# A change to a kernel

A Trainium2 kernel in raw Bass. Each change is traced through the code before it is run; then its result is given, and at the end why.

## The inputs

From the reference program:

~~~python
D_MODEL = 1024
BATCH = 1
SEQ = 512
DEPTH = 1
CTX_LEN = 256
GRID_W = 64
A_HEADS = 4
A_DK = 128
A_DV = 128
A_KW = A_HEADS * A_DK
A_VW = A_HEADS * A_DV
A_CHUNK = 64
B_WIDTH = 512
HYENA_ORDER = 2
HYENA_SHORT = 3
HYENA_EMB = 33
HYENA_BANDS = (HYENA_EMB - 1) // 2
HYENA_FFN = 64
HYENA_FAST_DECAY = 0.3
HYENA_SLOW_DECAY = 1.5
HYENA_TARGET = 1e-2
HYENA_SHIFT = 0.05
HYENA_L1_EPS = 1e-6
D_FF = 2816
N_MOD = 9
RMS_EPS = 1e-6
COL_V = 0
COL_FFW = COL_V + A_VW
COL_FBW = COL_FFW + A_KW
COL_Q = COL_FBW + A_KW
COL_G = COL_Q + A_KW
COL_HY = COL_G + A_VW
COL_MERGE = COL_HY + 3 * B_WIDTH
IN_COLS = COL_MERGE + 2 * D_MODEL
DEPTH_2 = 2
D_MIX = D_MODEL
HEAD_DIM = 64
CONV_CH = D_MIX // 4
CONV_K = 3
ATT_HEADS = D_MIX // 2 // HEAD_DIM
ATT_KV_HEADS = 2
ATT_GROUP = ATT_HEADS // ATT_KV_HEADS
WINDOW = 128
BLOCK = 128
GLA_HEADS = D_MIX // 4 // HEAD_DIM
GLA_DK = HEAD_DIM
GLA_DV = HEAD_DIM
GLA_RANK = 16
GLA_NORMALIZER = 16.0
GLA_CHUNK = 32
N_MOD_2 = 6
ROPE_BASE = 10000.0
def setup_inputs(seed=0):
    out = dict(first_inputs(seed))
    for name, value in second_inputs(seed + 1).items():
        if name != "x":
            out[name + "_2"] = value
    return out
def setup_inputs(seed=0):
    import zlib
    import numpy as np
    out = dict(_drawn_inputs(seed))
    spreads = {}
    factors = {'ctx': 8.0,
     'c_ctx': 8.0,
     'mod_b': 2.809,
     'hgrn_lb_logits': 8.0,
     'hyena_conv_b': 6.863,
     'hyena_freq1': 5.181,
     'hyena_freq2': 7.065,
     'b_mod_2': 2.707,
     'norm1_g_2': 3.669,
     'norm2_g_2': 18.112,
     'attn_sink_2': 64.0,
     'gla_gate_b_2': 5.022,
     'gla_norm_g_2': 37.866,
     'final_norm_g_2': 21.373}
    for name, (base, spread) in spreads.items():
        noise = np.random.default_rng([zlib.crc32(name.encode()), seed]).standard_normal(out[name].shape)
        drawn = base * np.exp(spread * noise) if base else spread * noise
        out[name] = __import__('jax').numpy.asarray(drawn.astype(out[name].dtype))
    for name, factor in factors.items():
        out[name] = (out[name] * factor).astype(out[name].dtype)
    return out
~~~

## The kernel

This version passes the check below. Parts that the changes do not touch are left out, as marked.

~~~python
import itertools
from contextlib import ExitStack
from contextlib import contextmanager
import numpy as np
import concourse.bass as bass
from concourse import mybir
ALU = mybir.AluOpType
ACT = mybir.ActivationFunctionType
AX = mybir.AxisListType
F32 = mybir.dt.float32
F32R = mybir.dt.float32r
U8 = mybir.dt.uint8
I32 = mybir.dt.int32
P = 128
D = 1024
KC = D // P
NX = 512
NCTX = 256
NT = NX + NCTX
# ... lines 20 to 22 left out
F_THIRDS = (8, 8, 6)
# ... lines 24 to 38 left out
VEC_AT = {}
# ... lines 40 to 44 left out
class Tally:
# ... lines 46 to 48 left out
    def now(self, name, more=0, share=1):
        base = self.n.get(name, 0) // share + more
        per = self.per.get(name, 0) // share
        return self.i * per + base if self.i is not None and per else base
    def passed(self, name, count=1):
        self.n[name] = self.n.get(name, 0) + count
    def next(self, name, count=1):
        self.passed(name, count)
        return self.now(name)
    @contextmanager
    def turns(self, i, turns, **per):
        before = dict(self.n)
# ... lines 61 to 68 left out
    def take(self, kind):
        self.passed(kind)
        return (self.n[kind] - 1) % 2
    def place(self, kind, back=0):
        return (self.n.get(kind, 0) - back) % 2
    def free(self, kind, back=0):
        return self.read(kind, back, 1)
    def read(self, kind, back=1, more=2):
        base = (self.n.get(kind, 0) - back) // 2 + more
        per = self.per.get(kind, 0) // 2
        return self.i * per + base if self.i is not None and per else base
# ... lines 80 to 96 left out
def build(nc, ins, out):
# ... lines 98 to 100 left out
    with ExitStack() as ctx:
        def at(name, shape, words, dt=F32, parts=P):
            t = nc.alloc_sbuf_tensor_at(name, [parts, *shape], dt, offset=base + 4 * words)
            return t
        def fixed(name, shape, dt=F32, parts=P):
            return at(name, shape, A[name], dt, parts)
        def arena(name, shape, words, dt=F32, parts=P):
# ... lines 108 to 110 left out
        ident, ones, rot = (fixed(n, [P]) for n in ("ident", "ones", "rot"))
# ... lines 112 to 119 left out
        hgv = fixed("hgv", [KC, 2])
        lb = fixed("lb", [4, 8])
        small = fixed("small", [64])
# ... lines 123 to 130 left out
        H = fixed("H", [KC, NT])
# ... lines 132 to 139 left out
        rstd = arena("rstd", [NT], 18 * NT)
# ... lines 141 to 143 left out
        tile_squares = (arena("sq_tile", [1, NT], 15360), arena("ssq_tile", [NT], 16128))
# ... lines 145 to 236 left out
        ps = ctx.enter_context(nc.psum_tensor("ps", [P, 4, 1024], F32))
        cb_wide = ps[:, 0:2, :]
        def gslot(s):
            return ps[:, s, :]
# ... lines 241 to 246 left out
        def mslot(s):
            return ps[:, 2 + s, :]
# ... lines 249 to 253 left out
        def vec(name, i=0, n=1):
            a, _ = VEC_AT[name]
            return vecs[:, a + i:a + i + n]
        def semaphore(name):
            return ctx.enter_context(nc.semaphore(name))
# ... lines 259 to 261 left out
        misc_done = semaphore("misc_done")
        dve_step = semaphore("dve_step")
        act_step = semaphore("act_step")
# ... lines 265 to 272 left out
        sq_ready = semaphore("sq_ready")
        ssq_step = semaphore("ssq_step")
        both_ready = semaphore("both_ready")
        both_step = semaphore("both_step")
# ... lines 277 to 282 stand in the diff
        hhi_ready = semaphore("hhi_ready")
        hid_ready = semaphore("hid_ready")
        arg_ready = semaphore("arg_ready")
# ... lines 286 to 315 left out
        y_ready = semaphore("y_ready")
# ... lines 317 to 333 left out
        exp_ready = semaphore("exp_ready")
# ... lines 335 to 344 left out
        slot_free = [semaphore(f"slot_free{s}") for s in range(2)]
        misc_free = [semaphore(f"misc_free{s}") for s in range(2)]
# ... lines 347 to 351 left out
        def pe_tile(pe, tally, groups, order=None, half_done=None):
# ... lines 353 to 355 left out
            for gi, blocks in enumerate(groups):
                slot = tally.take("group")
                pe.wait_ge(slot_free[slot], tally.free("group", 1))
# ... lines 359 to 371 left out
        def pe_pair(pe, tally, steps, spans, order):
# ... lines 373 to 377 left out
            for k, t in itertools.product(range(steps), range(2)):
                if k == 0:
                    pe.wait_ge(tile_lo, tally.now("tile_used", t + 1))
                    pe.wait_ge(slot_free[slots[t]], frees[t])
# ... lines 382 to 394 left out
        def pe_x_step(pe, tally, k, with_ctx):
            s = tile_slot(tally)
            if k == 0:
                pe.wait_ge(tile_lo, tally.now("tile_used", 1))
                pe.wait_ge(slot_free[tally.place("group")], tally.free("group"))
            slot = tally.place("group")
# ... lines 401 to 432 left out
        def pe_x_tiles(pe, tally, count, with_ctx, order=None, spans=x_spans):
            for n in range(count):
                pe_tile(pe, tally, [[(k, spans(k, with_ctx)) for k in range(KC)]], order if n == 0 else None)
        def split_tile(act, tally):
            ahead = tally.n["tile_used"] - 1 + RING
            if tally.i is None and ahead >= n_tiles:
                return
            s = ahead % RING
            want = 16 * (ahead // RAW + 1)
            if tally.i is not None:
                want = tally.i * (16 * tally.per["tile_used"] // RAW) + want
            act.wait_ge(tile_used, tally.now("tile_used"))
            act.wait_ge(landed[s % RAW], want)
            act.activation(wr_hi[:, s, :], raw[:, s % RAW, :], ACT.Copy).then_inc(tile_hi, 1)
            act.wait_ge(tile_hi, tally.next("tile_hi"))
        def dve_low_tile(dve, tally):
            ahead = tally.n["tile_used"] - 1 + RING
            if tally.i is None and ahead >= n_tiles:
                return
            s = tally.n.get("tile_hi", 0) % RING
            dve.wait_ge(tile_hi, tally.next("tile_hi"))
            dve.tensor_tensor(wr_lo[:, s, :], raw[:, s % RAW, :], wr_hi[:, s, :], ALU.subtract).then_inc(tile_lo, 1)
        def act_proj(act, tally, dst, n, func=ACT.Copy, done=None):
            tally.passed("tile_used")
            slot = tally.take("group")
            act.wait_ge(tile_used, tally.now("tile_used"))
            pieces = dst if isinstance(dst, list) else [(dst, 0, n)]
            for pi, (o, a, b) in enumerate(pieces):
                ins = act.activation(o, gslot(slot)[:, a:b], func)
                if pi < len(pieces) - 1:
                    ins.then_inc(act_step, 1)
                    act.wait_ge(act_step, tally.next("act_step"))
                else:
                    ins.then_inc(slot_free[slot], 1)
                    act.wait_ge(slot_free[slot], tally.read("group"))
            split_tile(act, tally)
        def skip_tiles(tally, tiles, groups=None):
            tally.passed("tile_used", tiles)
            tally.passed("group", tiles if groups is None else groups)
# ... lines 472 to 485 left out
        def dve_mod_products(dve, tally, tile, factors, sums, vectors, product):
            for v in range(vectors):
                ins = dve.tensor_tensor_reduce(out=product, in0=tile, in1=factors[:, v, :],
                                               scale=1.0, scalar=0.0, op0=ALU.mult, op1=ALU.add,
# ... lines 490 to 501 left out
        def pe_token_sums(pe, tally, squares, columns):
            place = tally.place("misc_done")
            pe.wait_ge(misc_free[place], tally.free("misc_done"))
# ... lines 505 to 513 left out
        def pe_spread(pe, tally, first, n, groups=1):
            place = tally.place("misc_done")
            pe.wait_ge(misc_free[place], tally.free("misc_done"))
# ... lines 517 to 525 left out
        def pe_square_sums(pe, tally, squares, n, step=(ssq_step, "ssq_step"), ready=(sq_ready, "sq_ready")):
            pe.wait_ge(step[0], tally.next(step[1], KC))
            place = tally.place("misc_done")
            pe.wait_ge(misc_free[place], tally.free("misc_done"))
            m = mslot(place)
            spans = ((0, NX), (NX, NT))[:2 if n == NT else 1]
            for a, b in spans:
                pe.matmul(m[:, a:b], ones[:, :], squares[1][:, a:b], start=True, stop=False)
            pe.wait_ge(ready[0], tally.next(ready[1], KC))
            for a, b in spans:
                last = pe.matmul(m[:, a:b], ones[:, :], squares[0][:, 0, a:b],
                                 start=False, stop=True)
            last.then_inc(misc_done, 1)
            tally.passed("misc_done")
        def act_inverse(act, tally, dst, columns, width, done):
            ms = tally.take("misc_done")
            act.wait_ge(misc_done, tally.now("misc_done"))
            act.activation(dst, mslot(ms)[:, 0:columns], ACT.Ln, bias=small[:, 48:49], scale=1.0 / width
                           ).then_inc(misc_free[ms], 1)
            act.wait_ge(misc_free[ms], tally.read("misc_done"))
# ... lines 546 to 554 stand in the diff
                tally.passed("both_ready")
                return
            dve.wait_ge(both_ready, tally.next("both_ready"))
            ssq = both_squares[1]
            dve.tensor_tensor(ssq[:, :], ssq[:, :], both_squares[0][:, 0, :], ALU.add).then_inc(both_step, 1)
            dve.wait_ge(both_step, tally.next("both_step"))
        def dve_sum_start(dve, tally, squares, n):
            dve.memset(squares[1][:, 0:n], 0.0).then_inc(ssq_step, 1)
# ... lines 563 to 569 stand in the diff
            dve.tensor_tensor(ssq[:, 0:n], ssq[:, 0:n], squares[0][:, place, 0:n], ALU.add).then_inc(ssq_step, 1)
            dve.wait_ge(ssq_step, tally.next("ssq_step"))
        def act_both_square(act, tally, m):
            act.wait_ge(both_step, tally.next("both_step"))
            act.activation(both_squares[0][:, 0, 0:NX], H[:, m, 0:NX], ACT.Square, scale=lrs32[:, m:m + 1]
                           ).then_inc(act_step, 1)
            act.wait_ge(act_step, tally.next("act_step"))
            act.activation(both_squares[0][:, 0, NX:NT], H[:, m, NX:NT], ACT.Square).then_inc(both_ready, 1)
            act.wait_ge(both_ready, tally.next("both_ready"))
        def act_gain(act, tally):
            act.activation(lrs32[:, 0:KC], vec("final_w", 0, KC), ACT.Square).then_inc(act_step, 1)
            act.wait_ge(act_step, tally.next("act_step"))
            act.activation(lrs32[:, 0:KC], lrs32[:, 0:KC], ACT.Ln, bias=small[:, 48:49]).then_inc(act_step, 1)
            act.wait_ge(act_step, tally.next("act_step"))
            act.activation(lrs32[:, 0:KC], lrs32[:, 0:KC], ACT.Exp, scale=0.5).then_inc(act_step, 1)
            act.wait_ge(act_step, tally.next("act_step"))
        def norm_out(part, m, ffn):
            if ffn:
                return xa[part][:, m, :, 0:NX // 2], xa[part][:, m, :, NX // 2:NT // 2]
            return in_two(xx[part][:, m, :]), in_two(xc[part][:, m, :])
        def act_norm(act, tally, with_ctx, shift=0, final=False, both=False, ffn=False):
            n = NT if with_ctx else NX
            if both:
                ms = tally.take("misc_done")
                act.wait_ge(misc_done, tally.now("misc_done"))
                act.activation(rstd[:, 0:NX], mslot(ms)[:, 0:NX], ACT.Ln, bias=small[:, 49:50], scale=1.0 / D
                               ).then_inc(act_step, 1)
                act.wait_ge(act_step, tally.next("act_step"))
                act.activation(rstd[:, NX:NT], mslot(ms)[:, NX:NT], ACT.Ln, bias=small[:, 48:49], scale=1.0 / D
                               ).then_inc(misc_free[ms], 1)
                act.wait_ge(misc_free[ms], tally.read("misc_done"))
# ... lines 601 to 607 stand in the diff
                act.wait_ge(xt_ready, tally.next("xt_ready"))
                dst, dst_ctx = norm_out(0, m, ffn)
                ins = act.activation(dst, in_two(xt[:, m % 2, 0:NX]), ACT.Identity,
                                     bias=mods[:, 8 * shift + m, 0:1])
                if with_ctx:
                    ins.then_inc(act_step, 1)
                    act.wait_ge(act_step, tally.next("act_step"))
                    act.wait_ge(xt_ready, tally.next("xt_ready"))
                    ins = act.activation(dst_ctx, in_two(xt[:, m % 2, NX:NT]), ACT.Identity,
                                         bias=mods[:, 8 * shift + m, 1:2])
                ins.then_inc(xhi_ready, 1)
                act.wait_ge(xhi_ready, tally.next("xhi_ready"))
# ... lines 620 to 631 stand in the diff
                    ).then_inc(dve_step, 1)
                dve.wait_ge(dve_step, tally.next("dve_step"))
                if gain is not None:
                    dve.tensor_tensor(scv[:, :, :], scv[:, :, :],
                                      gain.unsqueeze(2).broadcast_to([P, KC, 2]), ALU.mult).then_inc(dve_step, 1)
                    dve.wait_ge(dve_step, tally.next("dve_step"))
            if both:
                dve.tensor_tensor(scv[:, :, 0], scv[:, :, 0], vec("final_w", 0, KC), ALU.mult).then_inc(dve_step, 1)
# ... lines 640 to 647 stand in the diff
                dst, dst_ctx = norm_out(1, m, ffn)
                ins = dve.scalar_tensor_tensor(out=dst, in0=in_two(xt[:, m % 2, 0:NX]),
                                               scalar=mods[:, 8 * shift + m, 0:1], in1=high,
                                               op0=ALU.add, op1=ALU.subtract)
                if with_ctx:
                    ins = dve.scalar_tensor_tensor(out=dst_ctx, in0=in_two(xt[:, m % 2, NX:NT]),
                                                   scalar=mods[:, 8 * shift + m, 1:2], in1=high_ctx,
# ... lines 655 to 657 left out
            for m in range(KC):
                if final is not None:
                    dve.scalar_tensor_tensor(out=H[:, m, 0:n], in0=H[:, m, 0:n], scalar=final[:, m:m + 1],
# ... lines 661 to 671 stand in the diff
                ins.then_inc(xt_ready, 1)
# ... lines 673 to 678 stand in the diff
                dve.wait_ge(final_ready, tally.now("final_ready"))
            if both:
                tally.take("misc_done")
        def dve_block_end(dve, tally):
            dve.wait_ge(both_root, tally.next("both_root"))
            for m in range(KC):
                dve.scalar_tensor_tensor(out=H[:, m, 0:NX], in0=H[:, m, 0:NX], scalar=vec("final_w", m),
# ... lines 686 to 688 left out
        def pe_ffn(pe, tally, with_ctx):
            x_before = tally.n.get("x_ready", 0)
            tally.passed("x_ready", KC)
            for third, F in enumerate(F_THIRDS):
# ... lines 693 to 698 left out
                before = tally.n.get("hid_ready", 0)
                tally.passed("hid_ready", F)
                with pe.Fori(0, 2) as i, tally.turns(i, 2, tile_used=4, group=4):
                    for q in range(4):
                        pe_tile(pe, tally, [[(k, hid_spans(k, with_ctx)) for k in range(F)]],
                                (hid_ready, before) if q == 0 else None)
        def act_ffn(act, tally, with_ctx, both=False):
            n = NT if with_ctx else NX
            for third, F in enumerate(F_THIRDS):
                with act.Fori(0, F // 2) as i, tally.turns(i, F // 2, tile_used=4, group=4, tile_hi=4, hhi_ready=2):
                    for q in range(2):
                        tally.passed("tile_used")
                        slot = tally.take("group")
                        act.wait_ge(slot_free[tally.place("group", 4)], tally.read("group", 4))
                        act.wait_ge(tile_used, tally.now("tile_used"))
                        act.activation(parts(ff_gate[:, q, :], with_ctx), gparts(slot, with_ctx), ACT.Silu).then_inc(slot_free[slot], 1)
                        act.wait_ge(slot_free[slot], tally.read("group"))
                        split_tile(act, tally)
                        tally.passed("tile_used")
                        tally.take("group")
                        act.wait_ge(slot_free[tally.place("group", 1)], tally.read("group", 1))
                        act.activation(hid[0][:, bass.ds(i * 2 + q, 1), 0:n], ff_raw[:, q:q + 1, 0:n],
                                       ACT.Copy).then_inc(hhi_ready, 1)
                        act.wait_ge(hhi_ready, tally.next("hhi_ready"))
                        split_tile(act, tally)
                final_third = third == len(F_THIRDS) - 1
                if final_third:
                    act.preload_act_table_set(LOG_EXP)
                if both and final_third:
                    act_gain(act, tally)
                    act.wait_ge(ctx2_landed, 16)
# ... lines 730 to 739 stand in the diff
                            skip_tiles(tally, 1)
                            split_tile(act, tally)
        def dve_ffn(dve, tally, with_ctx, gate, factor, plan=None, both=False):
            n = NT if with_ctx else NX
            bias, m0, loops, which = plan or (0, 0, (0,) * 6, 0)
            if plan is not None:
                dve.wait_ge(cb_ready, which + 1)
            for third, F in enumerate(F_THIRDS):
                vectors = loops[2 * third]
                with dve.Fori(0, F // 2) as i, tally.turns(i, F // 2, tile_used=4, group=4, hhi_ready=2, hid_ready=2, tile_hi=4,
                                                           mod_used=4 if vectors else 0, dve_step=4 * vectors - 3 if vectors else 0):
                    for q in range(2):
# ... lines 752 to 755 left out
                        slot = tally.take("group")
                        dve.wait_ge(slot_free[tally.place("group", 2)], tally.read("group", 2))
                        dve.wait_ge(tile_used, tally.now("tile_used"))
                        dve.tensor_tensor(parts(ff_raw[:, q, :], with_ctx), gparts(slot, with_ctx),
                                          parts(ff_gate[:, q, :], with_ctx), ALU.mult).then_inc(slot_free[slot], 1)
                        dve.wait_ge(slot_free[slot], tally.read("group"))
                        dve_low_tile(dve, tally)
# ... lines 763 to 765 left out
                        dve.tensor_tensor(hid[1][:, bass.ds(i * 2 + q, 1), 0:n], ff_raw[:, q:q + 1, 0:n],
                                          hid[0][:, bass.ds(i * 2 + q, 1), 0:n], ALU.subtract).then_inc(hid_ready, 1)
                        dve.wait_ge(hid_ready, tally.next("hid_ready"))
                        dve_low_tile(dve, tally)
                    if vectors:
                        dve_mod_bias(dve, tally, bias, i * 4 + m0, vectors)
                m0 += 2 * F if vectors else 0
                if third == 0:
                    dve.tensor_scalar(hgv[:, :, :], mods[:, 8 * gate:8 * gate + 8, :], factor, None, ALU.mult
# ... lines 775 to 777 left out
                final_third = third == len(F_THIRDS) - 1
                def residual(m, q):
                    if vectors:
                        dve_mod_tile(dve, tally, q, vectors, mslot(0))
# ... lines 782 to 788 stand in the diff
                    dve_sum_start(dve, tally, tile_squares, n)
                    if both:
                        dve.memset(both_squares[1][:, :], 0.0).then_inc(both_step, 1)
                        dve.wait_ge(both_step, tally.next("both_step"))
                    for m in range(KC):
                        residual(m, m % 4)
# ... lines 795 to 801 stand in the diff
                    with dve.Fori(0, 2) as i, tally.turns(i, 2, tile_used=4, group=4, mod_used=4 if vectors else 0,
                                                          tile_hi=4, dve_step=4 * vectors - 3 if vectors else 0):
                        for q in range(4):
                            residual(i * 4 + q, q)
# ... lines 806 to 822 stand in the diff
            return ap.rearrange("p (n h b) -> p n h b", h=2, b=b)
        def chunks(ap):
            return ap.rearrange("p (c t) -> p c t", t=CH)
# ... lines 826 to 836 left out
        def pe_unit_head(pe, tally, U):
            pe.wait_ge(ke_ready, tally.next("ke_ready"))
            place = tally.place("misc_done")
            pe.wait_ge(misc_free[place], tally.free("misc_done"))
# ... lines 841 to 846 left out
        def pe_unit(pe, tally, U, q, k, vt, nsub, toks, ktok_ready, ahead, head):
# ... lines 848 to 850 left out
            if nsub == 1:
                place = tally.place("misc_done")
                pe.wait_ge(misc_free[place], tally.free("misc_done"))
# ... lines 854 to 861 left out
            pe.wait_ge(misc_free[place], tally.free("misc_done"))
# ... lines 863 to 868 left out
            for li in range(len(LEVELS)):
# ... lines 870 to 873 left out
                pe.wait_ge(misc_free[place], tally.free("misc_done"))
# ... lines 875 to 888 left out
            pe.wait_ge(misc_free[place], tally.free("misc_done"))
# ... lines 890 to 903 left out
        def pe_gated_unit(pe, tally, U, vt, toks, ktok_ready, between, head, gate):
# ... lines 905 to 909 left out
            pe.wait_ge(misc_free[place], tally.free("misc_done"))
# ... lines 911 to 916 left out
            for li in range(len(LEVELS)):
# ... lines 918 to 921 left out
                pe.wait_ge(misc_free[place], tally.free("misc_done"))
# ... lines 923 to 934 left out
            pe.wait_ge(misc_free[place], tally.free("misc_done"))
# ... lines 936 to 951 left out
        def act_decays(act, tally, U, scale):
            end = 0 if U["bw"] else CH - 1
            act.wait_ge(decay_in, tally.next("decay_in"))
            act.activation(U["eq"][:, :], U["cum"][:, :], ACT.Exp, scale=scale).then_inc(act_step, 1)
            act.wait_ge(act_step, tally.next("act_step"))
            act.activation(U["ek"][:, :], U["ek"][:, :], ACT.Exp, scale=scale).then_inc(act_step, 1)
            act.wait_ge(act_step, tally.next("act_step"))
# ... lines 959 to 961 left out
        def act_level(act, tally, U, li, toks, scale):
            act.wait_ge(ex_in, tally.next("ex_in"))
            x = halves(U["ex"][li % 3][:, 0:toks], LEVELS[li])
            for h in range(2):
                sign = 1.0 if h != U["bw"] else -1.0
                act.activation(x[:, :, h, :], x[:, :, h, :], ACT.Exp, scale=sign * scale).then_inc(ex_out, 1)
# ... lines 968 to 986 left out
        def act_gated_unit(act, tally, U, toks, scale, clear, between):
# ... lines 988 to 990 left out
            for h in range(2):
                f = slice(h * HD, (h + 1) * HD)
                ins = act.activation(U["S"][f, 1:6, f], src[f, :, f], ACT.Copy)
                if h == 0:
                    ins.then_inc(act_step, 1)
                    act.wait_ge(act_step, tally.next("act_step"))
# ... lines 997 to 1017 left out
        def act_put(act, tally, U, li, nsub, toks, ms, done, read):
            b, bw, nch = LEVELS[li], U["bw"], toks // CH
            act.wait_ge(misc_done, done)
            for n in range(HD // b):
# ... lines 1022 to 1026 left out
                if n < HD // b - 1:
                    ins.then_inc(act_step, 1)
                    act.wait_ge(act_step, tally.next("act_step"))
# ... lines 1030 to 1066 left out
        def dve_unit(dve, tally, U, q, k, nsub, toks, oacc, ahead, head, clear=False):
# ... lines 1068 to 1110 left out
            for n_, c in enumerate(order[:5]):
                src = add[:, c * P:(c + 1) * P]
                if nsub == 2:
                    src = U["Z"][:, 1, c * P:(c + 1) * P]
                    dve.tensor_tensor(halves(src, HD), halves(add[:, c * P:(c + 1) * P], HD),
                                      blk[:, :].unsqueeze(1).unsqueeze(3).broadcast_to([P, 1, 2, HD]), ALU.mult).then_inc(dve_step, 1)
# ... lines 1117 to 1121 left out
                    ins = dve.scalar_tensor_tensor(out=dst, in0=U["S"][:, n_, :], scalar=U["dec"][:, c:c + 1], in1=src,
                                                   op0=ALU.mult, op1=ALU.add)
# ... lines 1124 to 1197 left out
                dve.scalar_tensor_tensor(out=U["S"][:, n_ + 2, :], in0=U["S"][:, n_ + 1, :], scalar=U["dec"][:, c:c + 1],
                                         in1=U["S"][:, n_ + 2, :], op0=ALU.mult, op1=ALU.add).then_inc(s_step, 1)
# ... lines 1200 to 1470 left out
        def dve_filters(dve, tally):
            dve.memset(fzero[0:1, :], 0.0).then_inc(dve_step, 1)
            dve.wait_ge(dve_step, tally.next("dve_step"))
            hy0, bias = VEC_AT["hyv"][0], VEC_AT["mod_b"][0]
# ... lines 1475 to 1565 left out
        def pe_values(pe, tally, count, vt, order=None):
            pe_pair(pe, tally, KC, lambda k: x_spans(k, True), order)
            for h in range(1, count + 1):
                if 1 < h < count:
                    pe_x_tiles(pe, tally, 1, True)
                if h:
                    back = 2 if h < count else 1
# ... lines 1573 to 1633 left out
        def act_forget(act, tally, u):
            tally.passed("tile_used")
            slot = tally.take("group")
# ... lines 1637 to 1865 left out
        def dve_hyena(dve, tally, finish):
            for g in range(4):
                hv = hvs[g % 2]
                skip_tiles(tally, 4)
                for o in range(2):
# ... lines 1871 to 1912 left out
                    skip, gain = hy_skip[:, 4 * o + g:4 * o + g + 1], hy_gain[:, 4 * o + g:4 * o + g + 1]
# ... lines 1914 to 1938 left out
        def pe_merge(pe, tally):
# ... lines 1940 to 1946 left out
            before = tally.n.get("y_ready", 0)
# ... lines 1948 to 1964 left out
        def dve_merge(dve, tally):
# ... lines 1966 to 1970 left out
            for m in range(KC):
                a, b = gate_at(2 * m), gate_at(2 * m + 1)
                tally.passed("tile_used")
                for half, t in enumerate((a, b)):
                    slot = tally.take("group")
# ... lines 1976 to 1992 left out
            for m in range(KC):
                tally.passed("tile_used")
                slot = tally.take("group")
# ... lines 1996 to 2056 left out
        def act_gla(act, tally, layer, toks):
# ... lines 2058 to 2066 left out
            for t in range(2):
                tally.passed("tile_used")
                slot = tally.take("group")
# ... lines 2070 to 2260 left out
        def pe_rope(pe, tally, src, back):
            pe.wait_ge(slot_free[tally.place("group", back)], tally.read("group", back))
            place = tally.place("misc_done")
            pe.wait_ge(misc_free[place], tally.free("misc_done"))
# ... lines 2265 to 2270 left out
        def pe_attention(pe, tally, toks):
            with_ctx = toks == NT
            pe_rope(pe, tally, hx[:, 6, :], 4)
            pe.wait_ge(slot_free[tally.place("group", 3)], tally.read("group", 3))
            place = tally.place("misc_done")
            pe.wait_ge(misc_free[place], tally.free("misc_done"))
# ... lines 2277 to 2294 left out
            def scores(p):
# ... lines 2296 to 2299 left out
                for _ in range(2):
                    places.append(tally.place("misc_done"))
                    pe.wait_ge(misc_free[places[-1]], tally.free("misc_done"))
# ... lines 2303 to 2312 left out
            def late_rope():
                back = tally.place("group", 1)
                pe.wait_ge(slot_free[back], tally.read("group", 1))
# ... lines 2316 to 2359 left out
        def act_attention(act, tally, layer, toks):
# ... lines 2361 to 2368 left out
            act.dma_start(H[:, :, 0:toks], h2_kept[:, :, 0:toks]).then_inc(h2_back, 16)
# ... lines 2370 to 2372 left out
            def expo(i):
# ... lines 2374 to 2379 left out
                act.activation(pr[:, i % 2, 0:n + 1], sl[:, i % 2, 0:n + 1], ACT.Exp, bias=small[:, w + 1:w + 2],
                               scale=-1.0, accum_out=small[:, total:total + 1]).then_inc(exp_ready, 1)
# ... lines 2382 to 2400 left out
        def dve_attention(dve, tally, layer, toks):
            skip_tiles(tally, 2)
            dve.wait_ge(rope_landed, 16 * (layer + 1))
            def rotate(dst, src, n, back=1):
                dve.wait_ge(slot_free[tally.place("group", back)], tally.read("group", back))
# ... lines 2406 to 2444 left out
            def top(i):
# ... lines 2446 to 2457 left out
                dve.tensor_tensor_reduce(out=sl[:, i % 2, 1:1 + n], in0=mslot(ms)[:, parts[0][1]:parts[0][1] + n],
                                         in1=amask[:, mask * P:mask * P + n], scale=-ATT_SCALE,
                                         scalar=sink, op0=ALU.add, op1=ALU.min,
                                         accum_out=small[:, w + 1:w + 2]).then_inc(misc_free[ms], 1)
# ... lines 2462 to 2469 left out
            def scale(p):
# ... lines 2471 to 2485 left out
            for p in range(pairs):
# ... lines 2487 to 2492 left out
                else:
                    scale(p - 1)
                if p > 2 and (p - 1) % (per // 2) == 0:
                    leave((p - 1) // (per // 2) - 1)
            scale(pairs - 1)
# ... lines 2498 to 2505 left out
        def act_out2(act, tally, n):
            act.preload_act_table_set(LOG_EXP)
            if n == NT:
# ... lines 2509 to 2516 stand in the diff
            if with_ctx:
                dve.tensor_copy(small[:, 0:1], vec("final_w")).then_inc(cb_free, 1)
                dve.wait_ge(cb_free, tally.next("cb_free"))
            dve.wait_ge(tile_lo, tally.n["tile_hi"])
            dve.wait_ge(h2_back, 16 if with_ctx else 32)
            dve_sum_start(dve, tally, tile_squares, NT if with_ctx else NX)
            for m in range(KC):
# ... lines 2524 to 2532 stand in the diff
        first = first_sp + first_act
        cb_first = (cb[:, :, :], ins["cb"][0])
        second = [(fw3[:, :, :], ins["fw3"]), (fwin[:, :, :, :], ins["fwin"]), (ones[:, :], ins["ones"])]
        third = [(H[:, :, :], ins["h"]), (pos_row[:, :, :], ins["pos_row"]), (pos_col[:, :, :], ins["pos_col"]),
# ... lines 2537 to 2540 left out
        def _(sp):
# ... lines 2542 to 2574 left out
            for turns, mods_too, free in TURNS:
                if free:
                    sp.wait_ge(cb_free, free)
# ... lines 2578 to 2592 left out
            for m in range(KC):
                sp.wait_ge(final_ready, KC + m + 1)
                sp.dma_start(out[m], H[:, m, 0:NX]).then_inc(out_landed, 16)
# ... lines 2596 to 2642 left out
        def _(act):
            tally = Tally()
            for stage in STAGES:
# ... lines 2646 to 2652 left out
                elif stage == "block1_mix":
                    act.dma_start(h_kept, H[:, :, 0:NX]).then_inc(h_stored, 16)
# ... lines 2655 to 2658 left out
                elif stage == "block1_ffn2":
                    act.dma_start(H[:, :, NX:NT], ins["ctx2"]).then_inc(ctx2_landed, 16)
# ... lines 2661 to 2663 left out
                elif stage[:-1] == "block2_mix":
                    toks = NT if stage[-1] == "0" else NX
                    layer = int(stage[-1])
                    if layer:
                        act.dma_start(h2_kept[:, :, 0:toks], H[:, :, 0:toks]).then_inc(h2_stored, 16)
# ... lines 2669 to 2679 left out
                elif stage == "final":
                    act_norm(act, tally, False, final=True)
        @block.vector
        def _(dve):
            tally = Tally()
            dve.memset(small[:, 48:49], EPS).then_inc(dve_step, 1)
            dve.wait_ge(dve_step, tally.next("dve_step"))
            dve.memset(small[:, 49:50], EPS * EPS).then_inc(dve_step, 1)
# ... lines 2688 to 2690 left out
            for j, place in enumerate((*slot_free, *misc_free)):
                dve.memset(small[:, 56 + j:57 + j], 0.0).then_inc(place, 1)
            dve.wait_ge(first_landed, 16 * len(first))
            for stage in STAGES:
                if stage == "filters":
# ... lines 2696 to 2699 left out
                    tally.passed("ssq_step", KC)
                    tally.passed("sq_ready", KC)
                elif stage == "block1_ffn1":
                    dve_norm(dve, tally, True, 0, 1, ffn=True)
# ... lines 2704 to 2710 stand in the diff
                elif stage == "block1_ffn2":
                    dve_norm(dve, tally, False, 6, 7)
                    dve_ffn(dve, tally, False, 8, 0.5, (VEC_AT["b_mod0"][0], 0, (2, 2, 2, 2, 0, 0), 1), both=True)
                elif stage[:-1] == "block2_mix":
                    layer = int(stage[-1])
# ... lines 2716 to 2729 stand in the diff
                    dve_norm(dve, tally, False, final=vec("final2", 0, 8))
STAGES = ("filters", "block1_ffn1", "block1_mix", "block1_ffn2", "block2_mix0", "block2_ffn0", "block2_mix1",
          "block2_ffn1", "final")
# ... lines 2733 to 2747 left out
FILTER_STEPS = tuple((c, (*kind, pair)) for c, kinds in enumerate((
# ... lines 2749 to 2793 left out
        later, earlier = ~first_q[0], first_q[0]
# ... lines 2795 to 2827 left out
    S = -np.sin(a)
# ... lines 2829 to 2871 left out
    row, col = (tok // grid).astype(np.float32), (tok % grid).astype(np.float32)
# ... lines 2873 to 2902 left out
    for layer in range(2):
# ... lines 2904 to 2960 left out
~~~

## The check

Each version is built for the chip and then run in the instruction-level simulator with its race detector on. The run must end, and the outputs must be finite and agree with the reference within bounds. A version can fail by a data race, a semaphore race, a deadlock, NaN or inf, wrong values, a read of memory that it has not written, or a refusal by the build. The simulator fills memory that was never written with NaN and refuses most reads of bytes that still belong to an earlier tile.

## Change 1, to the kernel above

~~~diff
--- before.py
+++ after.py
@@ -277,6 +277,7 @@
         both_root = semaphore("both_root")
         gain_ready = semaphore("gain_ready")
         root_ready = semaphore("root_ready")
+        part_ready = semaphore("part_ready")
         xt_ready = semaphore("xt_ready")
         xhi_ready = semaphore("xhi_ready")
         x_ready = semaphore("x_ready")
@@ -546,9 +547,16 @@
             act.activation(dst, dst, ACT.Exp, scale=-0.5).then_inc(done[0], 1)
             act.wait_ge(done[0], tally.next(done[1]))
         def act_square(act, tally, squares, m, n):
-            act.wait_ge(slot_free[tally.place("group", 1)], tally.read("group", 1))
+            back = tally.place("group", 1)
+            last = n == NT and m == KC - 1
             act.wait_ge(ssq_step, tally.next("ssq_step"))
-            act.activation(squares[0][:, 0:1, 0:n], H[:, bass.ds(m, 1), 0:n], ACT.Square).then_inc(sq_ready, 1)
+            if last:
+                act.wait_ge(part_ready, tally.next("part_ready"))
+                act.activation(squares[0][:, 0:1, 0:NX], H[:, m:m + 1, 0:NX], ACT.Square).then_inc(sq_ready, 1)
+                act.wait_ge(sq_ready, tally.next("sq_ready"))
+            act.wait_ge(slot_free[back], tally.read("group", 1))
+            a = NX if last else 0
+            act.activation(squares[0][:, 0:1, a:n], H[:, bass.ds(m, 1), a:n], ACT.Square).then_inc(sq_ready, 1)
             act.wait_ge(sq_ready, tally.next("sq_ready"))
         def dve_both_sum(dve, tally, m):
             if m == KC - 1:
@@ -563,7 +571,7 @@
             dve.wait_ge(ssq_step, tally.next("ssq_step"))
         def dve_sum(dve, tally, squares, m, place, n):
             if m == KC - 1:
-                tally.passed("sq_ready")
+                tally.passed("sq_ready", 2 if n == NT else 1)
                 return
             dve.wait_ge(sq_ready, tally.next("sq_ready"))
             ssq = squares[1]
@@ -601,7 +609,14 @@
                 act.activation(rstd[:, :], rstd[:, :], ACT.Exp, scale=-0.5).then_inc(root_ready, 1)
                 act.wait_ge(root_ready, tally.next("root_ready"))
             else:
-                act_inverse(act, tally, rstd[:, 0:n], n, D, (root_ready, "root_ready"))
+                for a, b in ((0, NX), (NX, NT))[:2 if with_ctx else 1]:
+                    ms = tally.take("misc_done")
+                    act.wait_ge(misc_done, tally.now("misc_done"))
+                    act.activation(rstd[:, a:b], mslot(ms)[:, a:b], ACT.Ln, bias=small[:, 48:49], scale=1.0 / D
+                                   ).then_inc(misc_free[ms], 1)
+                    act.wait_ge(misc_free[ms], tally.read("misc_done"))
+                    act.activation(rstd[:, a:b], rstd[:, a:b], ACT.Exp, scale=-0.5).then_inc(root_ready, 1)
+                    act.wait_ge(root_ready, tally.next("root_ready"))
             if final:
                 return
             for m in range(KC):
@@ -620,12 +635,22 @@
             if both:
                 act_inverse(act, tally, rstd1[:, :], NX, D, (both_root, "both_root"))
         def pe_norm(pe, tally, with_ctx, squares):
-            n = NT if with_ctx else NX
-            pe_square_sums(pe, tally, squares, n)
+            parted = with_ctx and squares is tile_squares
+            pe.wait_ge(ssq_step, tally.next("ssq_step", KC))
+            pe.wait_ge(sq_ready, tally.next("sq_ready", KC - 1))
+            for a, b in ((0, NX), (NX, NT))[:2 if with_ctx else 1]:
+                place = tally.place("misc_done")
+                pe.wait_ge(misc_free[place], tally.free("misc_done"))
+                m = mslot(place)
+                pe.matmul(m[:, a:b], ones[:, :], squares[1][:, a:b], start=True, stop=False)
+                if a == 0 or parted:
+                    pe.wait_ge(sq_ready, tally.next("sq_ready"))
+                pe.matmul(m[:, a:b], ones[:, :], squares[0][:, 0, a:b], start=False, stop=True).then_inc(misc_done, 1)
+                tally.passed("misc_done")
         def pe_both_norms(pe, tally):
             pe_square_sums(pe, tally, both_squares, NT, (both_step, "both_step"), (both_ready, "both_ready"))
             pe_square_sums(pe, tally, tile_squares, NX)
-        def dve_norm(dve, tally, with_ctx, shift=0, scale=0, gain=None, final=None, both=False, before=None, ffn=False):
+        def dve_norm(dve, tally, with_ctx, shift=0, scale=0, gain=None, final=None, both=False, before=None, ffn=False, low_tile=False):
             n = NT if with_ctx else NX
             if final is None:
                 dve.tensor_scalar(scv[:, :, :], mods[:, 8 * scale:8 * scale + 8, :], 1.0, None, ALU.add
@@ -640,8 +665,12 @@
                 dve.wait_ge(dve_step, tally.next("dve_step"))
             if before is not None:
                 before()
-            tally.take("misc_done")
-            dve.wait_ge(root_ready, tally.next("root_ready"))
+            if both or final is not None:
+                tally.take("misc_done")
+                dve.wait_ge(root_ready, tally.next("root_ready"))
+            def root():
+                tally.take("misc_done")
+                dve.wait_ge(root_ready, tally.next("root_ready"))
             def low(m):
                 dve.wait_ge(xhi_ready, tally.next("xhi_ready"))
                 high, high_ctx = norm_out(0, m, ffn)
@@ -661,11 +690,15 @@
                                              in1=rstd[:, 0:n], op0=ALU.mult, op1=ALU.mult).then_inc(final_ready, 1)
                     tally.passed("final_ready")
                     continue
+                if m == 0 and not both:
+                    root()
                 ins = dve.scalar_tensor_tensor(out=xt[:, m % 2, 0:NX], in0=H[:, m, 0:NX], scalar=scv[:, m, 0:1],
                                                in1=rstd[:, 0:NX], op0=ALU.mult, op1=ALU.mult)
                 if with_ctx:
                     ins.then_inc(xt_ready, 1)
                     tally.passed("xt_ready")
+                    if m == 0 and not both:
+                        root()
                     ins = dve.scalar_tensor_tensor(out=xt[:, m % 2, NX:NT], in0=H[:, m, NX:NT],
                                                    scalar=scv[:, m, 1:2], in1=rstd[:, NX:NT],
                                                    op0=ALU.mult, op1=ALU.mult)
@@ -673,6 +706,8 @@
                 dve.wait_ge(xt_ready, tally.next("xt_ready"))
                 if m:
                     low(m - 1)
+                if m == 1 and low_tile:
+                    dve_low_tile(dve, tally)
             if final is None:
                 low(KC - 1)
             else:
@@ -730,10 +765,13 @@
                 if final_third:
                     for m in range(KC):
                         skip_tiles(tally, 1)
-                        split_tile(act, tally)
+                        if m < KC - 1 or both:
+                            split_tile(act, tally)
                         act_square(act, tally, tile_squares, m, n)
                         if both:
                             act_both_square(act, tally, m)
+                        elif m == KC - 1:
+                            split_tile(act, tally)
                 else:
                     with act.Fori(0, 2) as i, tally.turns(i, 2, tile_used=4, group=4, tile_hi=4):
                         for q in range(4):
@@ -782,7 +820,7 @@
                     tally.passed("tile_used")
                     slot = tally.take("group")
                     dve.wait_ge(tile_used, tally.now("tile_used"))
-                    dve_residual(dve, tally, slot, m, with_ctx, wide=with_ctx)
+                    dve_residual(dve, tally, slot, m, with_ctx, wide=with_ctx, last=with_ctx and final_third and m == KC - 1)
                     if not final_third:
                         dve_low_tile(dve, tally)
                 if final_third:
@@ -795,7 +833,8 @@
                         dve_sum(dve, tally, tile_squares, m, 0, n)
                         if both:
                             dve_both_sum(dve, tally, m)
-                        dve_low_tile(dve, tally)
+                        if m < KC - 1 or both or not with_ctx:
+                            dve_low_tile(dve, tally)
                         if vectors and m % 4 == 3:
                             dve_mod_bias(dve, tally, bias, m - 3 + m0, vectors)
                 else:
@@ -806,17 +845,20 @@
                         if vectors:
                             dve_mod_bias(dve, tally, bias, i * 4 + m0, vectors)
                 m0 += 8 if vectors else 0
-        def dve_residual(dve, tally, slot, m, with_ctx, before=H, wide=False):
-            if wide:
-                for v, (a, b) in enumerate(((0, NX), (NX, NT))):
+        def dve_residual(dve, tally, slot, m, with_ctx, before=H, wide=False, last=False):
+            for v, (a, b) in enumerate(((0, NX), (NX, NT))[:2 if with_ctx else 1]):
+                if v and last:
+                    ins.then_inc(part_ready, 1)
+                    dve.wait_ge(part_ready, tally.next("part_ready"))
+                if wide:
                     stream = H[:, bass.ds(m, 1), a:b].rearrange("p o (b t) -> p o b t", b=2)
                     ins = dve.scalar_tensor_tensor(out=stream, in0=in_two(gslot(slot))[:, :, a // 2:b // 2].unsqueeze(1),
                                                    scalar=hgv[:, bass.ds(m, 1), v], in1=stream,
                                                    op0=ALU.mult, op1=ALU.add)
-            for v, (a, b) in enumerate(((0, NX), (NX, NT))[:2 if with_ctx else 1] if not wide else ()):
-                ins = dve.scalar_tensor_tensor(out=H[:, bass.ds(m, 1), a:b], in0=gslot(slot)[:, a:b].unsqueeze(1),
-                                               scalar=hgv[:, bass.ds(m, 1), v], in1=before[:, bass.ds(m, 1), a:b],
-                                               op0=ALU.mult, op1=ALU.add)
+                else:
+                    ins = dve.scalar_tensor_tensor(out=H[:, bass.ds(m, 1), a:b], in0=gslot(slot)[:, a:b].unsqueeze(1),
+                                                   scalar=hgv[:, bass.ds(m, 1), v], in1=before[:, bass.ds(m, 1), a:b],
+                                                   op0=ALU.mult, op1=ALU.add)
             ins.then_inc(slot_free[slot], 1)
             dve.wait_ge(slot_free[slot], tally.read("group"))
         def halves(ap, b):
@@ -2509,8 +2551,10 @@
                 act_mod_load(act, tally, 2)
             for m in range(KC):
                 skip_tiles(tally, 1)
-                split_tile(act, tally)
+                if m < KC - 1:
+                    split_tile(act, tally)
                 act_square(act, tally, tile_squares, m, n)
+            split_tile(act, tally)
         def dve_out2(dve, tally, with_ctx):
             dve.tensor_copy(hgv[:, :, :], mods[:, 16:24, :]).then_inc(dve_step, 1)
             dve.wait_ge(dve_step, tally.next("dve_step"))
@@ -2524,9 +2568,10 @@
                 tally.passed("tile_used")
                 slot = tally.take("group")
                 dve.wait_ge(tile_used, tally.now("tile_used"))
-                dve_residual(dve, tally, slot, m, with_ctx)
+                dve_residual(dve, tally, slot, m, with_ctx, last=with_ctx and m == KC - 1)
                 dve_sum(dve, tally, tile_squares, m, 0, NT if with_ctx else NX)
-                dve_low_tile(dve, tally)
+                if m < KC - 1:
+                    dve_low_tile(dve, tally)
         block = ctx.enter_context(nc.Block())
         first_act = [(fw1[:, :], ins["fw1"]), (fw2[:, :], ins["fw2"])]
         first_sp = [(fz[:, :], ins["fz"]), (vecs[:, :], ins["vecs"])]
@@ -2704,7 +2749,7 @@
                     dve.wait_ge(tile_lo, RING)
                     dve_ffn(dve, tally, True, 2, 0.5, (VEC_AT["mod_b"][0], 16, (2, 2, 1, 1, 0, 1), 0))
                 elif stage == "block1_mix":
-                    dve_norm(dve, tally, True, 3, 4)
+                    dve_norm(dve, tally, True, 3, 4, low_tile=True)
                     finish = dve_hgrn(dve, tally)
                     dve_hyena(dve, tally, finish)
                     dve_merge(dve, tally)
@@ -2716,14 +2761,16 @@
                     toks = NX if layer else NT
                     if layer == 0:
                         dve.wait_ge(ctx2_landed, 16)
-                    dve_norm(dve, tally, True, 0, 1, gain=vec("n1g", 8 * layer, 8), both=layer == 0)
+                    dve_norm(dve, tally, True, 0, 1, gain=vec("n1g", 8 * layer, 8), both=layer == 0,
+                             low_tile=layer == 1)
                     dve_gla(dve, tally, layer, toks)
                     dve_conv2_low(dve, tally, toks)
                     dve_attention(dve, tally, layer, toks)
                     dve_out2(dve, tally, toks == NT)
                 elif stage[:-1] == "block2_ffn":
                     layer = int(stage[-1])
-                    dve_norm(dve, tally, layer == 0, 3, 4, gain=vec("n2g", 8 * layer, 8), ffn=layer == 0)
+                    dve_norm(dve, tally, layer == 0, 3, 4, gain=vec("n2g", 8 * layer, 8), ffn=layer == 0,
+                             low_tile=True)
                     dve_ffn(dve, tally, layer == 0, 5, 1.0,
                             None if layer else (VEC_AT["b_mod1"][0], 0, (2, 1, 1, 1, 0, 0), 2))
                 elif stage == "final":
~~~

### Trace

1. The hunks in order.
 - New semaphore `part_ready`.
 - `act_square`: for n == NT and m == 7, squares 0:NX after `part_ready`, then NX:NT after `slot_free`; `sq_ready` rises twice.
 - `dve_sum` passes 2 instead of 1 `sq_ready`.
 - `act_norm`: one Ln/Exp pair per span, one `misc_done` place and one `root_ready` each.
 - `pe_norm`: one misc place per span (PSUM `ps[:, 2:4]`). `dve_norm` gains `low_tile` and `root()`.
 - `act_ffn`, `dve_ffn`, `act_out2`, `dve_out2`: the split and low part of the last ring tile move later.
 - `dve_residual`: loops merged, `part_ready` between the spans. Callers pass `low_tile`.

2. `part_ready` counts. DVE increments it with `last=with_ctx and final_third and m == KC - 1`, in block1_ffn1 and block2_ffn0, and in `dve_out2` for mix0. ACT waits under `n == NT and m == KC - 1` in the same three. Values 1, 2, 3 on both sides. For a Fori `m`, `final_third` is False and short-circuits the comparison. DVE writes `H[:, 7, NX:NT]` while ACT reads `H[:, 7, 0:NX]`: disjoint SBUF bytes, and ACT does not touch the group PSUM slot. Closed.

3. `sq_ready` and `ssq_step`. Memset plus seven sums gives 8 `ssq_step`. ACT gives 7 + 2 = 9 `sq_ready` for NT. PE waits 7, 8, then 9 where `parted`. DVE waits seven and passes 2. For the first norm (`filters`) the stage passes KC and PE takes 7 + 1; whether its squares are the other pair stands in omitted lines. The `both` norm keeps `pe_square_sums`, with n == NX squares: 8. ACT overwrites `squares[0]` for m = 7 only after `ssq_step` 8, so after the seventh sum read it. Closed.

4. Misc counts. With context and not `both`: PE passes 2, ACT takes 2, DVE calls `root()` twice at m == 0. Without context all take 1. For `both`: 1 + 1 on each engine. Final: 1. Totals agree. Span 0 writes the first bank of one mslot, span 1 the second bank of the other, so ACT's Ln of one never meets PE's write of the other.

5. `rstd` parts. ACT writes `rstd[:, NX:NT]` while DVE may read `rstd[:, 0:NX]`; DVE's second `root()` precedes its read of NX:NT. ACT finishes both Exps before it waits for `xt_ready`, so no cycle. `xt` is written for 0:NX at m = 0 while PE may still read the squares' NX:NT; the place of `xt` is left out, so this stays undecided.

6. Deferred ring tile. `act_square` for m = 7 comes first, then `split_tile` with the same `tile_used`. DVE does its low part at m == 1 of the next norm. Omitted in block1_ffn1: picked up in block1_mix. Omitted in mix0 and mix1 out: picked up in ffn0 and ffn1 (`low_tile=True`). Omitted in ffn0: picked up in mix1 (`layer == 1`). In ffn1 `not with_ctx` keeps it in place. ACT splits before `act_norm`, so DVE's `tile_hi` wait is met. The tile lies RING ahead, so its `tile_lo` is not needed by the first x tile. Closed.

7. The alternation of misc places has changed. Is any mslot used by fixed number? Yes: `dve_mod_tile(dve, tally, q, vectors, mslot(0))` inside `residual`, where `dve_mod_products` writes `out=product`. With plan `(2, 2, 1, 1, 0, 1)` in block1_ffn1, the form `m0 += 8 if vectors` and the final-third branch `if vectors and m % 4 == 3` indicate that loops[5] = 1 serves the last third's residuals (its assignment is left out). So DVE writes `mslot(0)` in each final residual m = 0..7.

8. Which PE write can meet it? DVE's order is sum of m = 6 (`ssq_step` 8), low tile, mod tile m = 7 into `mslot(0)`, `tile_used` wait, residual 7, `part_ready`. PE after its last tile waits `ssq_step` KC and `sq_ready` KC-1, both met before DVE's mod tile of m = 7. It then issues `matmul(m[:, 0:NX], ones, squares[1]..., start=True)`. The only other gate is `misc_free[place]`, which the printed mod path does not raise. If `place` is 0, that matmul and DVE's product writes hit one bank with no order. The Trainium skill (PSUM page) says a TensorE write and a VectorE access of one bank and quadrant at once raise PSUM_COLLISION.

9. Was that window open before? `pe_square_sums` also waited `ssq_step` KC and then wrote from `squares[1]` before the last `sq_ready`. The earlier version therefore needed `place` 1 there. Let c be the misc count before block1_ffn1's norm. That norm used one place, so block1_mix's norm used (c + 1) % 2, which must be 1: c is even. Now the block1_ffn1 norm uses two, so block1_mix's first span uses (c + 2) % 2 = 0. That is `mslot(0)`, the bank DVE writes. The filters' share of c is left out, but an odd c would have exposed the same pair in the passing kernel, unless an unseen wait or drain ordered it.

10. The second span goes to `mslot(1)`, after `sq_ready` 8, so after `part_ready` and all mod products; it is clean. The later plans `(2, 2, 2, 2, 0, 0)` and `(2, 1, 1, 1, 0, 0)` have no vectors in the final third, so only block1_ffn1 to block1_mix is exposed.

11. Weighing. The semaphore counts, deferred tile and split residual close. The riskiest access is the first-span matmul of block1_mix's norm into `mslot(place)`: the extra misc place in block1_ffn1 moves it by one, onto the scratch of `dve_mod_tile`, with nothing ordering it against the m = 7 product. The forecast is a PSUM race, less than certain since c, the `vectors` assignment and the body of `dve_mod_tile` are not printed.

Verdict before the run: it fails with a data race (chance of passing: 40 in 100).

### Result

The version failed with a data race.

~~~text
PsumBankConflict: PSUM bank conflict (core 0): DVE WRITE(ps) and the earlier PE WRITE(ps) both use PSUM bank 4, partitions 0-31, and nothing orders them: the earlier instruction is PE instruction #3263 and engine DVE is only synchronized with PE instructions through #3226.
Prior Instruction I-2503 :  PE Matmult wait:S[misc_free0]>=16 out=[dt.float32@ps_set+2048:[[4096, 128], [1, 512]]] in=[dt.float32@ssq_tile_90_set:[[768, 128], [1, 512]], dt.float32@ones_50_set:[[128, 128], [1, 128]]] start_tensor_calc=True stop_tensor_calc=False tile_size=(128, 128) tile_position=(0, 0) 
Current Instruction I-18899 : DVE TENSOR_TENSOR_REDUCE wait:S[mod_landed1]>=448 out=[dt.float32@ps_set+2048:[[4096, 128], [1, 1024]], dt.float32@modacc_58_set+6:[[8, 128], [1, 1]]] in=[dt.float32@raw_69_set+3072:[[4096, 128], [1, 1024]], dt.float32@cb_85_set:[[2048, 128], [1, 1024]], 0, 1] isa_opcode=174 verify=True op_name=TENSOR_TENSOR_REDUCE rd1_en=True subdim=0 shape=CustomDveShape.TTSS imm2=0.0 row=1 perf_max=0 stateful=False 
~~~

## Trying a fix

Steps 8 and 9: PE #3263 (I-2503, `ssq_tile`, `misc_free0`) is the first-span matmul; DVE's I-18899 is the product, both at `ps`+2048, bank 4. The last third's products need a bank PE leaves until they end: `mslot(1)`, gated by `sq_ready`; earlier thirds keep `mslot(0)`.

~~~diff
--- before.py
+++ after.py
@@ -817,5 +817,5 @@
                 def residual(m, q):
                     if vectors:
-                        dve_mod_tile(dve, tally, q, vectors, mslot(0))
+                        dve_mod_tile(dve, tally, q, vectors, mslot(1 if final_third else 0))
                     tally.passed("tile_used")
                     slot = tally.take("group")
~~~

The first span keeps `mslot(0)`. PE reaches `mslot(1)` only after the eighth `sq_ready`, which follows `part_ready` and therefore the last product. ACT's earlier read of `mslot(1)` precedes the second `root_ready` that DVE awaited. No count changes. What remains is the unseen body of `dve_mod_bias`, which might touch PSUM, and the place of `xt` against the squares, a possible second race. Neither seems likely, so a pass is favoured. Chance of passing: 84 in 100.

The patched version passed the check.

The pass confirms the diagnosis and clears the forecast's two guesses at left-out lines, the body of `dve_mod_bias` and the place of `xt`, for this check only; the patched version was not run on a chip. The patch cures the fault: waits the change already had order the new bank's two writers. It adds no wait and gives up no overlap, but still relies on the first span taking place 0.

## Why change 1 failed

The deciding rule, in the message and on the Trainium skill's PSUM page, is that accesses of two engines to one bank and quadrant must be ordered, whichever bytes they touch.

Before the change only parity protected these lines: block1_mix's norm stood at misc count 29, place 1, away from the fixed `mslot(0)`. On a chip the unordered pair can raise `PSUM_COLLISION` or leave products written over the sums (not run).

The trace in hindsight. The forecast of the trace was right. Steps 7 to 9 decided it, and they hold. The wait value 16 is `n // 2 + 1` at place 0, so n = 30 for block1_mix's first span and c = 28, which confirms "c is even" in step 9; the kernel before the change was safe by place, not by an unseen wait or by timing. Steps 7 and 9 rested on left-out lines, for `vectors` in the residuals and for the filters' share of c; the message shows the DVE product in `mslot(0)` and settles both. Step 5 left the place of `xt` undecided; the patched version keeps that order of writes, and its race check raised nothing.

To carry over. When a change makes a routine take one more slot of a two-place rotation, recompute the parity for every later user and compare it with any code that names one place by number, such as `mslot(0)`.
